# A change to a kernel

A Trainium2 kernel in Tile. Each change is traced through the code before it is run; then its result is given, and at the end why.

## The inputs

From the reference program:

~~~python
D_MODEL = 1024
BATCH = 1
SEQ = 1024
DEPTH = 2
N_MIXERS = 2
N_META = 16
N_HEADS = 16
QK_NOPE_DIM = 64
QK_ROPE_DIM = 32
QK_HEAD_DIM = QK_NOPE_DIM + QK_ROPE_DIM
V_HEAD_DIM = 64
Q_LORA_RANK = 384
KV_LORA_RANK = 256
ROPE_THETA = 10000.0
Q_BLOCK = 128
POOL_WINDOWS = (2, 4, 8, 16)
N_POOL_GROUPS = len(POOL_WINDOWS)
POOL_GROUP_DIM = D_MODEL // N_POOL_GROUPS
D_FF = 2816
CONV_WIDTH = 3
NORM_EPS = 1e-6
N_MLA_LAYERS = len(range(0, DEPTH, N_MIXERS))
N_POOL_LAYERS = DEPTH - N_MLA_LAYERS
kernel_name = "hybrid_mla_multiscale_pool_convffn"
_drawn_inputs = setup_inputs
def setup_inputs(seed: int = 0) -> dict:
    key = jax.random.key(seed)
    ks = jax.random.split(key, 24)
    f32 = jnp.float32
    def nrm(k, shape, fan_in):
        return jax.random.normal(k, shape, f32) * (fan_in ** -0.5)
    def gain(k, shape, s=0.05):
        return 1.0 + s * jax.random.normal(k, shape, f32)
    return {
        "x": jax.random.normal(ks[0], (BATCH, SEQ, D_MODEL), f32),
        "meta_tokens": jax.random.normal(ks[1], (N_META, D_MODEL), f32),
        "norm_mix_pre": gain(ks[2], (DEPTH, D_MODEL)),
        "norm_mix_post": gain(ks[3], (DEPTH, D_MODEL)),
        "norm_ffn_pre": gain(ks[4], (DEPTH, D_MODEL)),
        "norm_ffn_post": gain(ks[5], (DEPTH, D_MODEL)),
        "mla_w_dqkv": nrm(ks[6], (N_MLA_LAYERS, D_MODEL, Q_LORA_RANK + KV_LORA_RANK + QK_ROPE_DIM), D_MODEL),
        "mla_q_norm": gain(ks[7], (N_MLA_LAYERS, Q_LORA_RANK)),
        "mla_w_uq": nrm(ks[8], (N_MLA_LAYERS, Q_LORA_RANK, N_HEADS * QK_HEAD_DIM), Q_LORA_RANK),
        "mla_kv_norm": gain(ks[9], (N_MLA_LAYERS, KV_LORA_RANK)),
        "mla_w_ukv": nrm(ks[10], (N_MLA_LAYERS, KV_LORA_RANK, N_HEADS * (QK_NOPE_DIM + V_HEAD_DIM)), KV_LORA_RANK),
        "mla_w_o": nrm(ks[11], (N_MLA_LAYERS, N_HEADS * V_HEAD_DIM, D_MODEL), N_HEADS * V_HEAD_DIM),
        "pool_w_group": nrm(ks[12], (N_POOL_LAYERS, N_POOL_GROUPS, POOL_GROUP_DIM, POOL_GROUP_DIM), POOL_GROUP_DIM),
        "pool_scale": gain(ks[13], (N_POOL_LAYERS, D_MODEL), 0.1),
        "ffn_w_up": nrm(ks[14], (DEPTH, D_MODEL, 2 * D_FF), D_MODEL),
        "ffn_conv_w": nrm(ks[15], (DEPTH, CONV_WIDTH, 2 * D_FF), CONV_WIDTH),
        "ffn_conv_b": 0.01 * jax.random.normal(ks[16], (DEPTH, 2 * D_FF), f32),
        "ffn_w_down": nrm(ks[17], (DEPTH, D_FF, D_MODEL), D_FF),
    }
def setup_inputs(seed=0):
    import zlib
    import numpy as np
    out = dict(_drawn_inputs(seed))
    spreads = {}
    factors = {'ffn_conv_b': 5.211}
    for name, (base, spread) in spreads.items():
        noise = np.random.default_rng([zlib.crc32(name.encode()), seed]).standard_normal(out[name].shape)
        drawn = base * np.exp(spread * noise) if base else spread * noise
        out[name] = __import__('jax').numpy.asarray(drawn.astype(out[name].dtype))
    for name, factor in factors.items():
        out[name] = (out[name] * factor).astype(out[name].dtype)
    return out
~~~

## The kernel

This version passes the check below.

~~~python
from contextlib import ExitStack
import numpy as np
import concourse.bacc as bacc
import concourse.bass as bass
import concourse.tile as tile
from concourse import mybir
from concourse.bass_utils import run_bass_kernel_spmd
from concourse.masks import make_identity
F32 = mybir.dt.float32
F32R = mybir.dt.float32r
I32 = mybir.dt.int32
ALU = mybir.AluOpType
AF = mybir.ActivationFunctionType
AX = mybir.AxisListType
PSUM = bass.MemoryType.PSUM
NMETA, SEQ, D = 16, 1024, 1024
T = NMETA + SEQ
KD = D // 128
NH, DN, DR, DV = 16, 64, 32, 64
QL, KL = 384, 256
DFF = 2816
NJ = DFF // 128
JH = NJ // 2
CH = 260
HALF = 2 * CH
QT = 116
VE = 5
NQT = 9
EPS = 1e-6
SCALE = float((DN + DR) ** -0.5)
NEG = -3.0e38
G_MIXPRE, G_MIXPOST, G_FFNPRE, G_FFNPOST = 0, 16, 32, 48
G_QN, G_KVN, G_PS = 64, 67, 69
G_CONV = 77
G_CNT = G_CONV + 2 * 2 * NJ * 4
NPAR = G_CNT + 64
class Kern:
    def __init__(self, ctx, tc, io):
        self.ctx, self.tc, self.nc, self.io = ctx, tc, tc.nc, io
    def split(self, src, hi, lo, hi_eng="act", lo_eng="pool"):
        nc = self.nc
        if hi_eng == "act":
            nc.scalar.copy(hi, src)
        elif hi_eng == "pool":
            nc.gpsimd.tensor_scalar(hi, src, 1.0, 0.0, op0=ALU.mult, op1=ALU.add)
        else:
            nc.vector.tensor_copy(hi, src)
        eng = nc.gpsimd if lo_eng == "pool" else nc.vector
        eng.tensor_tensor(lo, src, hi.bitcast(F32), op=ALU.subtract)
    def par(self, col, n=1):
        return self.params[:, col:col + n]
    def inv_rms(self, accs, dim, rpool, tag):
        return self.inv_rms_b(self.inv_rms_a(accs, dim), len(accs), rpool, tag, 2)
    def inv_rms_a(self, accs, dim):
        nc = self.nc
        n = 4 * len(accs)
        ps = self.psum.tile([128, 512], F32, tag=self.sttag, bufs=2 if self.sttag == "st" else None, name="ps_st")
        for c, acc in enumerate(accs):
            for i in range(4):
                nc.tensor.matmul(ps[:65, 4 * c + i:4 * c + i + 1], acc[:, 65 * i:65 * i + 65],
                                 self.ones, start=True, stop=True)
        sm = self.small
        v = sm.tile([65, 8], F32, tag="nv", name="nv")
        nc.vector.tensor_scalar(v[:, :n], ps[:65, :n], 1.0 / dim, EPS, op0=ALU.mult, op1=ALU.add)
        yi = sm.tile([65, 8], I32, tag="ny", name="nyi")
        nc.vector.tensor_scalar(yi[:, :n], v[:, :n].bitcast(I32), -0.5, float(0x5F3759DF),
                                op0=ALU.mult, op1=ALU.add)
        y = yi[:, :n].bitcast(F32)
        for _ in range(3):
            a = sm.tile([65, 8], F32, tag="na", name="na")
            nc.vector.tensor_tensor(a[:, :n], y, y, op=ALU.mult)
            b = sm.tile([65, 8], F32, tag="nb", name="nb")
            nc.vector.scalar_tensor_tensor(b[:, :n], a[:, :n], -0.5, v[:, :n], op0=ALU.mult, op1=ALU.mult)
            y2 = sm.tile([65, 8], F32, tag="ny", name="ny")
            nc.vector.scalar_tensor_tensor(y2[:, :n], b[:, :n], 1.5, y, op0=ALU.add, op1=ALU.mult)
            y = y2[:, :n]
        return y
    def inv_rms_b(self, y, nch, rpool, tag, bufs):
        nc = self.nc
        R = rpool.tile([128, CH * nch], F32, tag=tag, name="R", bufs=bufs)
        for c in range(nch):
            pb = self.psum.tile([128, 512], F32, tag=self.sttag, bufs=2 if self.sttag == "st" else None, name="ps_bc")
            for i in range(4):
                q = 4 * c + i
                nc.tensor.matmul(pb[:, 65 * i:65 * i + 65], y[:, q:q + 1].broadcast_to([65, 128]),
                                 self.ident[:65, :65], start=True, stop=True)
            nc.scalar.copy(R[:, c * CH:(c + 1) * CH], pb[:, :CH])
        return R
    def run(self):
        ctx, tc, nc, io = self.ctx, self.tc, self.nc, self.io
        const = ctx.enter_context(tc.tile_pool(name="const", bufs=1))
        self.small = ctx.enter_context(tc.tile_pool(name="small", bufs=4))
        self.ident = const.tile([128, 128], F32, name="ident")
        make_identity(nc, self.ident)
        self.ones = const.tile([128, 1], F32, name="ones")
        nc.vector.memset(self.ones, 1.0)
        self.params = const.tile([128, NPAR], F32, name="params")
        self.halo = const.tile([128, 2 * NJ, 2], F32, name="halo")
        self.phalo = const.tile([128, KD, 16], F32, name="phalo")
        self.mla()
        self.dense()
    def mla(self):
        tc, nc, io = self.tc, self.nc, self.io
        with ExitStack() as es:
            lat = es.enter_context(tc.tile_pool(name="lat", bufs=1))
            self.ckv = [[lat.tile([128, T], F32R, name=f"ckv{x}{k}") for k in range(2)] for x in "hl"]
            self.cq = [[lat.tile([128, T], F32R, name=f"cq{x}{k}") for k in range(3)] for x in "hl"]
            self.ropec = lat.tile([128, T], F32, name="ropec")
            self.ropes = lat.tile([128, T], F32, name="ropes")
            self.kt = [[lat.tile([96, T], F32R, name=f"k{x}{i}") for x in "hl"] for i in range(4)]
            self.latent()
            self.attention()
    def latent(self):
        tc, nc, io = self.tc, self.nc, self.io
        with ExitStack() as es:
            wp = es.enter_context(tc.tile_pool(name="wd", bufs=1, reuse_waits="tile"))
            xp = es.enter_context(tc.tile_pool(name="xp", bufs=2, reuse_waits="tile"))
            self.psum = es.enter_context(tc.tile_pool(name="psd", bufs=6, space=PSUM))
            self.sttag = "st"
            NW = 736
            wh, wl = [], []
            for k in range(KD):
                wh.append(wp.tile([128, NW], F32R, name=f"wdh{k}"))
                wl.append(wp.tile([128, 640], F32R, name=f"wdl{k}"))
            for c in range(4):
                cs = slice(c * CH, (c + 1) * CH)
                xt, xh, xl = [], [], []
                for k in range(KD):
                    xt.append(xp.tile([128, CH], F32, tag="xt", name="xt", bufs=12))
                    xh.append(xp.tile([128, CH], F32R, tag="xh", name="xh", bufs=14))
                    xl.append(xp.tile([128, CH], F32R, tag="xl", name="xl", bufs=14))
                    nc.sync.dma_start(xt[k], io["x"][:, k, cs])
                    if c == 0:
                        if k == 0:
                            nc.scalar.dma_start(self.params, io["params"])
                        wr = xp.tile([128, 672], F32, tag="wr", name="wr", bufs=3)
                        nc.sync.dma_start(wr, io["w_dqkv"][k])
                        nc.scalar.copy(wh[k][:, 0:672], wr)
                        nc.vector.tensor_tensor(wl[k], wr[:, 0:640], wh[k][:, 0:640].bitcast(F32), op=ALU.subtract)
                        nc.vector.tensor_tensor(wh[k][:, 672:704], wr[:, 640:672],
                                                wh[k][:, 640:672].bitcast(F32), op=ALU.subtract)
                    g = self.par(G_MIXPRE + k)
                    nc.scalar.activation(xh[k], xt[k], AF.Copy, scale=g)
                    nc.vector.scalar_tensor_tensor(xl[k], xt[k], g, xh[k].bitcast(F32),
                                                   op0=ALU.mult, op1=ALU.subtract)
                if c == 0:
                    nc.scalar.dma_start(self.ropec, io["rope"][0])
                    nc.scalar.dma_start(self.ropes, io["rope"][1])
                acc = xp.tile([128, CH], F32, tag="acc", name="acc")
                for k in range(KD):
                    sq = xp.tile([128, CH], F32, tag="sq", name="sq")
                    nc.scalar.activation(acc if k == 0 else sq, xt[k], AF.Square)
                    if k:
                        nc.gpsimd.tensor_tensor(acc, acc, sq, op=ALU.add)
                outs = [("kv", 0), ("kv", 1), ("r", 0), ("q", 0), ("q", 1), ("q", 2)]
                pst = {}
                def mm(o, k):
                    kind, m = o
                    st, sp = k == 0, k == KD - 1
                    if k == 0:
                        pst[o] = self.psum.tile([128, 512], F32, tag="ps", name="ps_d")
                    ps = pst[o]
                    if kind == "r":
                        nc.tensor.matmul(ps[:64, :CH], wh[k][:, 640:704], xh[k], start=st, stop=False)
                        nc.tensor.matmul(ps[:64, :CH], wh[k][:, 640:704], xl[k], start=False, stop=sp)
                        return
                    f = (384 if kind == "kv" else 0) + 128 * m
                    nc.tensor.matmul(ps[:, :CH], wh[k][:, f:f + 128], xh[k], start=st, stop=False)
                    nc.tensor.matmul(ps[:, :CH], wh[k][:, f:f + 128], xl[k], start=False, stop=False)
                    nc.tensor.matmul(ps[:, :CH], wl[k][:, f:f + 128], xh[k], start=False, stop=sp)
                if c == 0:
                    for k in range(KD):
                        for o in outs:
                            mm(o, k)
                R = self.inv_rms([acc], D, xp, "R")
                if c:
                    for o in outs:
                        for k in range(KD):
                            mm(o, k)
                for kind, n, dst, gcol in (("kv", 2, self.ckv, G_KVN), ("q", 3, self.cq, G_QN)):
                    cf = xp.tile([128, n, CH], F32, tag="c" + kind, name="c" + kind, bufs=1)
                    acc2 = xp.tile([128, CH], F32, tag="acc" + kind, name="acc2")
                    for m in range(n):
                        nc.vector.tensor_tensor(cf[:, m], pst[(kind, m)][:, :CH], R, op=ALU.mult)
                        sq = xp.tile([128, CH], F32, tag="sq", name="sq")
                        nc.scalar.activation(acc2 if m == 0 else sq, cf[:, m], AF.Square)
                        if m:
                            nc.gpsimd.tensor_tensor(acc2, acc2, sq, op=ALU.add)
                    R2 = self.inv_rms([acc2], 128 * n, xp, "R2" + kind)
                    for m in range(n):
                        nc.vector.scalar_tensor_tensor(cf[:, m], cf[:, m], self.par(gcol + m), R2,
                                                       op0=ALU.mult, op1=ALU.mult)
                        self.split(cf[:, m], dst[0][m][:, cs], dst[1][m][:, cs])
                    if kind == "kv":
                        ps = pst[("r", 0)]
                        r0 = xp.tile([32, CH], F32, tag="r0", name="r0")
                        r1 = xp.tile([32, CH], F32, tag="r1", name="r1")
                        nc.scalar.copy(r0, ps[32:64, :CH])
                        nc.vector.tensor_tensor(r0, ps[0:32, :CH], r0, op=ALU.add)
                        nc.vector.tensor_tensor(r0, r0, R[:32], op=ALU.mult)
                        nc.vector.stream_shuffle(r1, r0, [(i + 16) % 32 for i in range(32)])
                        nc.vector.tensor_tensor(r0, r0, self.ropec[:32, cs], op=ALU.mult)
                        nc.gpsimd.tensor_tensor(r1, r1, self.ropes[:32, cs], op=ALU.mult)
                        nc.vector.tensor_tensor(r0, r0, r1, op=ALU.add)
                        rh = xp.tile([32, CH], F32R, tag="rh", name="rh")
                        rl = xp.tile([32, CH], F32R, tag="rl", name="rl")
                        self.split(r0, rh, rl)
                        for i in range(4):
                            nc.sync.dma_start(self.kt[i][0][64:96, cs].bitcast(F32), rh.bitcast(F32))
                            nc.sync.dma_start(self.kt[i][1][64:96, cs].bitcast(F32), rl.bitcast(F32))
    QB = [(0, 348), (348, 348), (696, 344)]
    def attention(self):
        tc, nc, io = self.tc, self.nc, self.io
        with ExitStack() as es:
            ap = es.enter_context(tc.tile_pool(name="ap", bufs=2, reuse_waits="tile"))
            self.ap = ap
            self.pss = es.enter_context(tc.tile_pool(name="pss", bufs=4, space=PSUM, reuse_waits="tile"))
            self.pst = es.enter_context(tc.tile_pool(name="pst", bufs=2, space=PSUM, reuse_waits="tile"))
            self.psp = es.enter_context(tc.tile_pool(name="psp", bufs=2, space=PSUM, reuse_waits="tile"))
            self.mask = ap.tile([QT, 464], F32, name="mask", bufs=1)
            nc.sync.dma_start(self.mask, io["mask"])
            self.qt, self.vt, self.qr = {}, {}, {}
            self.proj_group(0)
            self.proj_pair(0)
            self.proj_v(0, 0, NQT)
            pend = None
            for h in range(NH):
                for b in range(3):
                    P = self.scores(h, b)
                    if pend is not None:
                        ins = self.values(*pend)
                        if h and h % 4 == 0 and b == 0:
                            with tc.issue_after(ins):
                                self.proj_v(h // 4, VE, NQT)
                    pend = (h, b, P)
                if h % 2 == 0 and h + 2 < NH:
                    if (h + 2) % 4 == 0:
                        self.proj_group((h + 2) // 4)
                    self.proj_pair(h // 2 + 1)
                    if (h + 2) % 4 == 0:
                        self.proj_v((h + 2) // 4, 0, VE)
            self.values(*pend)
    def wload(self, src, n, v=""):
        nc, ap = self.nc, self.ap
        w = 512 if v else 384
        r = ap.tile([128, 512], F32, tag="war", name="war")
        hi = ap.tile([128, w], F32R, tag="wah" + v, name="wah", bufs=1 if v else 2)
        lo = ap.tile([128, w], F32R, tag="wal" + v, name="wal", bufs=1 if v else 2)
        nc.sync.dma_start(r[:, :n], src)
        self.split(r[:, :n], hi[:, :n], lo[:, :n])
        return hi, lo
    def proj3(self, ps, pairs, n):
        nc = self.nc
        last = len(pairs) - 1
        for i, (wh, wl, xh, xl) in enumerate(pairs):
            nc.tensor.matmul(ps, wh, xh, start=i == 0, stop=False)
            nc.tensor.matmul(ps, wh, xl, start=False, stop=False)
            nc.tensor.matmul(ps, wl, xh, start=False, stop=i == last)
    def proj_group(self, g):
        nc, io, ap = self.nc, self.io, self.ap
        hi, lo = self.wload(io["w_uqr"][g], 384)
        for x in range(4):
            self.qt[4 * g + x] = None
        self.qr[g] = []
        for (q0, qn) in self.QB:
            ps = self.psp.tile([128, 512], F32, tag="pp", name="ps_qr")
            self.proj3(ps[:, :qn], [(hi[:, 128 * k:128 * k + 128], lo[:, 128 * k:128 * k + 128],
                                     self.cq[0][k][:, q0:q0 + qn], self.cq[1][k][:, q0:q0 + qn])
                                    for k in range(3)], qn)
            t0 = ap.tile([128, 348], F32, tag="rt0", name="rt0", bufs=1)
            t1 = ap.tile([128, 348], F32, tag="rt1", name="rt1", bufs=1)
            nc.scalar.copy(t0[:, :qn], ps[:, :qn])
            nc.vector.stream_shuffle(t1[:, :qn], t0[:, :qn], [(i + 16) % 32 for i in range(32)])
            nc.gpsimd.tensor_tensor(t0[:, :qn], t0[:, :qn], self.ropec[:, q0:q0 + qn], op=ALU.mult)
            nc.gpsimd.tensor_tensor(t1[:, :qn], t1[:, :qn], self.ropes[:, q0:q0 + qn], op=ALU.mult)
            nc.vector.tensor_tensor(t0[:, :qn], t0[:, :qn], t1[:, :qn], op=ALU.add)
            rh = ap.tile([128, 348], F32R, tag="rqh", name="rqh", bufs=3)
            rl = ap.tile([128, 348], F32R, tag="rql", name="rql", bufs=3)
            self.split(t0[:, :qn], rh[:, :qn], rl[:, :qn])
            self.qr[g].append((rh, rl))
    def proj_v(self, g, j0, j1):
        nc, io, ap = self.nc, self.io, self.ap
        if j0 == 0:
            self.wv = self.wload(io["w_uv"][g], 512, "v")
            self.vt[g] = []
        hi, lo = self.wv
        for j in range(j0, j1):
            t0, n = j * QT, min(QT, T - j * QT)
            ps = self.psp.tile([128, 512], F32, tag="pp", name="ps_v")
            self.proj3(ps[:n, :256], [(self.ckv[0][k][:, t0:t0 + n], self.ckv[1][k][:, t0:t0 + n],
                                       hi[:, 256 * k:256 * k + 256], lo[:, 256 * k:256 * k + 256])
                                      for k in range(2)], 256)
            v = ap.tile([QT, 4, 2, 64], F32R, tag="v", name="v", bufs=14)
            pv = ps[:n, :256].rearrange("p (h d) -> p h d", d=64)
            nc.scalar.copy(v[:n, :, 0], pv)
            nc.vector.tensor_tensor(v[:n, :, 1], pv, v[:n, :, 0].bitcast(F32), op=ALU.subtract)
            self.vt[g].append(v)
    def proj_pair(self, p):
        nc, io, ap = self.nc, self.io, self.ap
        for kind, nk, src in (("k", 2, self.ckv), ("q", 3, self.cq)):
            hi, lo = self.wload(io["w_uk" if kind == "k" else "w_uqn"][p], 128 * nk)
            if kind == "q":
                for x in range(2):
                    self.qt[2 * p + x] = [ap.tile([96, T], F32R, tag="q" + y, name="q" + y, bufs=3) for y in "hl"]
            for bi, (q0, qn) in enumerate(self.QB):
                ps = self.psp.tile([128, 512], F32, tag="pp", name="ps_qk")
                self.proj3(ps[:, :qn], [(hi[:, 128 * k:128 * k + 128], lo[:, 128 * k:128 * k + 128],
                                         src[0][k][:, q0:q0 + qn], src[1][k][:, q0:q0 + qn])
                                        for k in range(nk)], qn)
                for x in range(2):
                    h = 2 * p + x
                    th, tl = self.kt[h % 4] if kind == "k" else self.qt[h]
                    nc.scalar.copy(th[:64, q0:q0 + qn], ps[64 * x:64 * x + 64, :qn])
                    nc.vector.tensor_tensor(tl[:64, q0:q0 + qn], ps[64 * x:64 * x + 64, :qn],
                                            th[:64, q0:q0 + qn].bitcast(F32), op=ALU.subtract)
                    if kind == "q":
                        r = 32 * (h % 4)
                        rh, rl = self.qr[h // 4][bi]
                        nc.sync.dma_start(th[64:96, q0:q0 + qn].bitcast(F32), rh[r:r + 32, :qn].bitcast(F32))
                        nc.sync.dma_start(tl[64:96, q0:q0 + qn].bitcast(F32), rl[r:r + 32, :qn].bitcast(F32))
    KCH = [[(0, 116)], [(0, 232)], [(0, 348)], [(0, 464)], [(0, 256), (256, 324)], [(0, 348), (348, 348)],
           [(0, 406), (406, 406)], [(0, 464), (464, 464)], [(0, 348), (348, 348), (696, 344)]]
    def scores(self, h, b):
        nc, ap, sm = self.nc, self.ap, self.small
        qh, ql = self.qt[h]
        kh, kl = self.kt[h % 4]
        res = []
        for i in range(3 * b, 3 * b + 3):
            q0, n = i * QT, min(QT, T - i * QT)
            chunks = self.KCH[i]
            nchk = len(chunks)
            P = ap.tile([QT, T], F32, tag="P", name="P", bufs=5)
            mx = sm.tile([QT, 4], F32, tag="mx", name="mx")
            pss = []
            for ci, (c0, cn) in enumerate(chunks):
                ps = self.pss.tile([128, 512], F32, tag="s", name="ps_s")
                w = max(cn, 256)
                qs, ks = slice(q0, q0 + n), slice(c0, c0 + w)
                nc.tensor.matmul(ps[:n, :w], qh[:, qs], kh[:, ks], start=True, stop=False)
                nc.tensor.matmul(ps[:n, :w], ql[:, qs], kh[:, ks], start=False, stop=False)
                nc.tensor.matmul(ps[:n, :w], qh[:, qs], kl[:, ks], start=False, stop=True)
                pss.append(ps)
                if ci < nchk - 1:
                    nc.vector.reduce_max(mx[:n, ci:ci + 1], ps[:n, :cn], axis=AX.X)
            if nchk == 3:
                nc.vector.tensor_tensor(mx[:n, 1:2], mx[:n, 0:1], mx[:n, 1:2], op=ALU.max)
            o = 464 - cn if n == QT else 116
            nc.vector.tensor_tensor_reduce(
                out=ps[:n, :cn], in0=ps[:n, :cn], in1=self.mask[:n, o:o + cn], op0=ALU.add, op1=ALU.max,
                scale=1.0, scalar=mx[:n, nchk - 2:nchk - 1] if nchk > 1 else NEG, accum_out=mx[:n, 3:4])
            nm = sm.tile([QT, 1], F32, tag="nm", name="nm")
            nc.vector.tensor_scalar(nm[:n], mx[:n, 3:4], -SCALE, None, op0=ALU.mult)
            es = sm.tile([QT, 4], F32, tag="es", name="es")
            for ci, (c0, cn) in enumerate(chunks):
                nc.scalar.activation(P[:n, c0:c0 + cn], pss[ci][:n, :cn], AF.Exp, bias=nm[:n], scale=SCALE,
                                     accum_out=es[:n, ci:ci + 1])
            if nchk > 1:
                nc.vector.reduce_sum(es[:n, 3:4], es[:n, :nchk], axis=AX.X)
            rs = sm.tile([QT, 1], F32, tag="rs", name="rs")
            nc.vector.reciprocal(rs[:n], es[:n, 3:4] if nchk > 1 else es[:n, 0:1])
            nk = min(T, (i + 1) * QT)
            nc.gpsimd.tensor_scalar(P[:n, :nk], P[:n, :nk], rs[:n], 1.0, op0=ALU.mult, op1=ALU.mult)
            res.append((P, n))
        return res
    def values(self, h, b, P):
        nc, ap = self.nc, self.ap
        q0, qn = self.QB[b]
        po = self.psp.tile([128, 512], F32, tag="pp", name="ps_o")
        last = 3 * b + 2
        for j in range(last + 1):
            k0, kn = j * QT, min(QT, T - j * QT)
            pt = self.pst.tile([128, 512], F32, tag="t", name="ps_t")
            d = max(j - 3 * b, 0)
            for x in range(d, 3):
                Pi, n = P[x]
                nc.tensor.transpose(pt[:kn, x * QT:x * QT + n], Pi[:n, k0:k0 + kn], self.ident[:n, :n])
            th = ap.tile([QT, 348], F32R, tag="pth", name="pth", bufs=7)
            tl = ap.tile([QT, 348], F32R, tag="ptl", name="ptl", bufs=7)
            e0 = d * QT
            r0 = 0 if d == 0 else qn - 256
            if e0 > r0:
                nc.gpsimd.memset(th[:kn, r0:e0].bitcast(F32), 0.0)
                nc.gpsimd.memset(tl[:kn, r0:e0].bitcast(F32), 0.0)
            nc.scalar.copy(th[:kn, e0:qn], pt[:kn, e0:qn])
            nc.vector.tensor_tensor(tl[:kn, e0:qn], pt[:kn, e0:qn], th[:kn, e0:qn].bitcast(F32), op=ALU.subtract)
            v = self.vt[h // 4][j][:kn, h % 4].rearrange("p x d -> p (x d)")
            nc.tensor.matmul(po[:, r0:qn], v, th[:kn, r0:qn], start=j == 0, stop=False)
            ins = nc.tensor.matmul(po[:, r0:qn], v, tl[:kn, r0:qn], start=False, stop=j == last)
        o = ap.tile([64, 348], F32, tag="o", name="o")
        nc.scalar.copy(o[:, :qn], po[64:128, :qn])
        nc.vector.tensor_tensor(o[:, :qn], po[0:64, :qn], o[:, :qn], op=ALU.add)
        nc.sync.dma_start(self.io["o"][64 * h:64 * h + 64, q0:q0 + qn], o[:, :qn])
        return getattr(ins, "ins", ins)
    def dense(self):
        tc, nc, io, ctx = self.tc, self.nc, self.io, self.ctx
        P = lambda name, bufs, **kw: ctx.enter_context(tc.tile_pool(name=name, bufs=bufs, reuse_waits="tile", **kw))
        self.wp, self.ab, self.hp, self.gp = P("wp", 4), P("ab", 1), P("hp", 1), P("gp", 1)
        self.fp, self.up, self.tp = P("fp", 8), P("up", 3), P("tp", 4)
        self.psum = P("psf", 8, space=PSUM)
        self.sttag = "ps"
        self.H, self.A, self.bg = {}, {}, []
        O = [self.wo_load(hf) for hf in range(2)]
        F, acc = self.wo(0, O[0])
        self.bg.append(self.after_mixer(0, F, acc, 0, True))
        F, acc = self.wo(1, O[1])
        self.drain()
        self.bg.append(self.after_mixer(1, F, acc, 0, False))
        for L in range(2):
            self.L = L
            for hf in range(2):
                Fa = None
                for part in range(2):
                    G = self.ffn_up(hf, part)
                    self.drain()
                    if part == 1 and hf == 0:
                        self.bg.append(self.pre(1, L))
                    if part == 1 and hf == 1 and L == 0:
                        self.bg.append(self.pre(0, 1))
                    F, acc = self.ffn_down(part, G, Fa)
                    Fa = F
                    self.drain()
                self.bg.append(self.after_ffn(hf, F, acc, L))
        self.drain()
    def tick(self):
        while self.bg:
            try:
                next(self.bg[0])
                return
            except StopIteration:
                self.bg.pop(0)
    def drain(self):
        while self.bg:
            self.tick()
    def after_mixer(self, hf, F, acc, L, pre):
        acc = yield from self.post(hf, F, acc, G_MIXPOST + 8 * L)
        yield from self.ffn_norm(hf, acc)
        if pre:
            yield from self.pre(hf, L)
    def after_ffn(self, hf, F, acc, L):
        nc = self.nc
        self.hload(hf, self.io["h"])
        acc = yield from self.post(hf, F, acc, G_FFNPOST + 8 * L, last=L == 1)
        if L == 1:
            return
        R = yield from self.inv_rms_steps(acc, "Rp")
        F, acc = yield from self.poolmix(hf, R)
        yield from self.after_mixer(hf, F, acc, 1, False)
    def ffn_norm(self, hf, acc):
        self.Rffn[hf] = yield from self.inv_rms_steps(acc, f"Rf{hf}")
    def inv_rms_steps(self, acc, tag):
        st = self.inv_rms_a([acc[:, :CH], acc[:, CH:]], D)
        yield
        R = self.inv_rms_b(st, 2, self.tp, tag, 1)
        yield
        return R
    def hload(self, hf, src):
        self.H[hf] = []
        for k in range(KD):
            h = self.hp.tile([128, HALF], F32, tag=f"H{k}", name="H")
            self.nc.sync.dma_start(h, src[:, k, hf * HALF:(hf + 1) * HALF])
            self.H[hf].append(h)
    def wo_load(self, hf):
        nc, io = self.nc, self.io
        hs = slice(hf * HALF, (hf + 1) * HALF)
        pool, tag = ((self.ab, "a"), (self.gp, "g"))[hf]
        oh, ol = [], []
        for k in range(KD):
            r = self.wp.tile([128, 1024], F32, tag="wr", name="or", bufs=3)
            nc.sync.dma_start(r[:, :HALF], io["o"][128 * k:128 * k + 128, hs])
            hi = pool.tile([128, HALF], F32R, tag=f"{tag}h{k}", name="oh")
            lo = pool.tile([128, HALF], F32R, tag=f"{tag}l{k}", name="ol")
            self.split(r[:, :HALF], hi, lo, lo_eng="dve")
            oh.append(hi)
            ol.append(lo)
        return oh, ol
    def wtile(self, src, nk, pool=False):
        nc = self.nc
        n = 128 * nk
        r = self.wp.tile([128, 1024], F32, tag="wr", name="wr", bufs=3)
        if pool:
            hi = self.wp.tile([128, 512], F32R, tag="pwh", name="pwh", bufs=1)
            lo = self.wp.tile([128, 512], F32R, tag="pwl", name="pwl", bufs=1)
        else:
            hi = self.wp.tile([128, 1024], F32R, tag="wh", name="wh")
            lo = self.wp.tile([128, 1024], F32R, tag="wl", name="wl")
        nc.sync.dma_start(r[:, :n], src)
        self.split(r[:, :n], hi[:, :n], lo[:, :n])
        return [(hi[:, 128 * k:128 * k + 128], lo[:, 128 * k:128 * k + 128]) for k in range(nk)]
    def mm_half(self, W, xh, xl, k0=0, nk=None, ps=None):
        nc = self.nc
        if ps is None:
            ps = [self.psum.tile([128, 512], F32, tag="ps", name="ps_m") for _ in range(2)]
        last = (nk or len(W)) - 1
        cs = [slice(c * CH, (c + 1) * CH) for c in range(2)]
        for i, (wh, wl) in enumerate(W):
            k = k0 + i
            for c in range(2):
                nc.tensor.matmul(ps[c][:, :CH], wh, xh[k][:, cs[c]], start=k == 0, stop=False)
            for c in range(2):
                nc.tensor.matmul(ps[c][:, :CH], wh, xl[k][:, cs[c]], start=False, stop=False)
            for c in range(2):
                nc.tensor.matmul(ps[c][:, :CH], wl, xh[k][:, cs[c]], start=False, stop=k == last)
        return ps
    def addsq(self, acc, t):
        nc = self.nc
        if acc is None:
            acc = self.tp.tile([128, HALF], F32, tag="acc", name="acc", bufs=2)
            nc.scalar.activation(acc, t, AF.Square)
        else:
            sq = self.tp.tile([128, HALF + 16], F32, tag="tc", name="sq")
            nc.scalar.activation(sq[:, :HALF], t, AF.Square)
            nc.vector.tensor_tensor(acc, acc, sq[:, :HALF], op=ALU.add)
        return acc
    def wo(self, hf, O):
        nc, io = self.nc, self.io
        if hf == 0:
            self.Rffn = {}
            self.hload(0, io["x"])
        F, acc = [], None
        for m in range(KD):
            ps = self.mm_half(self.wtile(io["w_o"][m], KD), *O)
            f = self.fp.tile([128, HALF], F32, tag="F", name="F")
            for c in range(2):
                nc.scalar.copy(f[:, c * CH:(c + 1) * CH], ps[c][:, :CH])
            F.append(f)
            acc = self.addsq(acc, f)
            self.tick()
        if hf == 0:
            return F, acc
        self.drain()
        self.hload(1, io["x"])
        return F, acc
    def post(self, hf, F, acc, gcol, last=False):
        nc = self.nc
        R = yield from self.inv_rms_steps(acc, "Rp")
        acc = None
        for k in range(KD):
            nc.vector.scalar_tensor_tensor(F[k], F[k], self.par(gcol + k), R, op0=ALU.mult, op1=ALU.mult)
            h = self.H[hf][k]
            nc.vector.tensor_tensor(h, h, F[k], op=ALU.add)
            if last:
                nc.sync.dma_start(self.io["out"][:, k, hf * HALF:(hf + 1) * HALF], h)
            else:
                acc = self.addsq(acc, h)
            if k % 4 == 3:
                yield
        return acc
    def pre(self, hf, L):
        nc = self.nc
        R = self.Rffn[hf]
        ah, al = [], []
        self.A[hf] = ah, al
        for k in range(KD):
            h = self.H[hf][k]
            t = self.tp.tile([128, HALF + 16], F32, tag="tc", name="ta")
            nc.vector.scalar_tensor_tensor(t[:, :HALF], h, self.par(G_FFNPRE + 8 * L + k), R,
                                           op0=ALU.mult, op1=ALU.mult)
            hi = self.ab.tile([128, HALF], F32R, tag=f"ah{k}", name="ah")
            lo = self.ab.tile([128, HALF], F32R, tag=f"al{k}", name="al")
            self.split(t[:, :HALF], hi, lo, lo_eng="dve")
            ah.append(hi)
            al.append(lo)
            nc.sync.dma_start(self.io["h"][:, k, hf * HALF:(hf + 1) * HALF], h)
            if k % 2 == 1:
                yield
    def ffn_up(self, hf, part):
        nc, io, L = self.nc, self.io, self.L
        ah, al = self.A[hf]
        gh, gl = [], []
        for jj in range(JH):
            j = part * JH + jj
            cv = []
            for gv in range(2):
                idx = gv * NJ + j
                ps = self.mm_half(self.wtile(io["w_up"][L, j, :, gv], KD), ah, al)
                u = self.up.tile([128, HALF + 2], F32, tag=f"u{gv}", name="u", bufs=3 - gv)
                if hf == 0:
                    nc.gpsimd.memset(u[:, 0:2], 0.0)
                else:
                    nc.gpsimd.tensor_scalar(u[:, 0:2], self.halo[:, idx], 1.0, 0.0, op0=ALU.mult, op1=ALU.add)
                for c in range(2):
                    nc.scalar.copy(u[:, 2 + c * CH:2 + (c + 1) * CH], ps[c][:, :CH])
                if hf == 0:
                    nc.gpsimd.tensor_scalar(self.halo[:, idx], u[:, HALF:HALF + 2], 1.0, 0.0,
                                            op0=ALU.mult, op1=ALU.add)
                p0 = G_CONV + (L * 2 * NJ + idx) * 4
                c = self.tp.tile([128, HALF], F32, tag="t", name="cv")
                nc.vector.tensor_scalar(c, u[:, 2:HALF + 2], self.par(p0 + 2), self.par(p0 + 3),
                                        op0=ALU.mult, op1=ALU.add)
                nc.vector.scalar_tensor_tensor(c, u[:, 1:HALF + 1], self.par(p0 + 1), c, op0=ALU.mult, op1=ALU.add)
                nc.vector.scalar_tensor_tensor(c, u[:, 0:HALF], self.par(p0), c, op0=ALU.mult, op1=ALU.add)
                cv.append(c)
                if gv == 0:
                    nc.scalar.activation(c, c, AF.Silu)
                    self.tick()
            nc.vector.tensor_tensor(cv[0], cv[0], cv[1], op=ALU.mult)
            hi = self.gp.tile([128, HALF], F32R, tag=f"gh{jj}", name="gh")
            lo = self.gp.tile([128, HALF], F32R, tag=f"gl{jj}", name="gl")
            self.split(cv[0], hi, lo, lo_eng="dve")
            gh.append(hi)
            gl.append(lo)
            self.tick()
        return gh, gl
    def ffn_down(self, part, G, F):
        nc, io, L = self.nc, self.io, self.L
        gh, gl = G
        out, acc = [], None
        src = lambda m, k0, nk: self.wtile(io["w_down"][L, part, m, :, k0:k0 + nk], nk)
        early = {}
        for m in range(2):
            early[m] = self.mm_half(src(m, 0, 6), gh, gl, 0, JH)
        for m in range(KD):
            ps = early[m] if m in early else self.mm_half(src(m, 0, 6), gh, gl, 0, JH)
            self.mm_half(src(m, 6, 5), gh, gl, 6, JH, ps)
            if F is None:
                f = self.fp.tile([128, HALF], F32, tag="F", name="F")
                for c in range(2):
                    nc.scalar.copy(f[:, c * CH:(c + 1) * CH], ps[c][:, :CH])
            else:
                f = F[m]
                for c in range(2):
                    cs = slice(c * CH, (c + 1) * CH)
                    nc.vector.tensor_tensor(f[:, cs], ps[c][:, :CH], f[:, cs], op=ALU.add)
                acc = self.addsq(acc, f)
            out.append(f)
            self.tick()
        return out, acc
    def poolmix(self, hf, R):
        nc, io = self.nc, self.io
        F, acc = [], None
        for g in range(4):
            win = 2 << g
            xh, xl = [], []
            for kk in range(2):
                k = 2 * g + kk
                a = self.tp.tile([128, HALF + 16], F32, tag="tc", name="pa")
                if hf == 0:
                    nc.gpsimd.memset(a[:, :16], 0.0)
                else:
                    nc.gpsimd.tensor_scalar(a[:, :16], self.phalo[:, k], 1.0, 0.0, op0=ALU.mult, op1=ALU.add)
                nc.vector.scalar_tensor_tensor(a[:, 16:], self.H[hf][k], self.par(G_MIXPRE + 8 + k), R,
                                               op0=ALU.mult, op1=ALU.mult)
                if hf == 0:
                    nc.gpsimd.tensor_scalar(self.phalo[:, k], a[:, HALF:HALF + 16], 1.0, 0.0,
                                            op0=ALU.mult, op1=ALU.add)
                s = a
                for l in range(g + 1):
                    d = 1 << l
                    lo, hi = 2 * d - 1, HALF + 16
                    n = self.tp.tile([128, HALF + 16], F32, tag="tc", name="psm")
                    nc.vector.tensor_tensor(n[:, lo:hi], s[:, lo:hi], s[:, lo - d:hi - d], op=ALU.add)
                    s = n
                mx = self.tp.tile([128, HALF + 16], F32, tag="tc", name="pmx")
                nc.vector.scalar_tensor_tensor(mx[:, 16:], s[:, 16:], 1.0 / win, a[:, 16:],
                                               op0=ALU.mult, op1=ALU.subtract)
                if hf == 0:
                    nc.vector.tensor_tensor(mx[:, 16:32], s[:, 16:32], self.par(G_CNT + 16 * g, 16), op=ALU.mult)
                    nc.vector.tensor_tensor(mx[:, 16:32], mx[:, 16:32], a[:, 16:32], op=ALU.subtract)
                hi_ = self.tp.tile([128, HALF], F32R, tag="xh", name="xh", bufs=2)
                lo_ = self.tp.tile([128, HALF], F32R, tag="xl", name="xl", bufs=2)
                self.split(mx[:, 16:], hi_, lo_, lo_eng="dve")
                xh.append(hi_)
                xl.append(lo_)
            W = self.wtile(io["w_pool"][g], 4, True)
            yield
            for m in range(2):
                ps = self.mm_half([W[2 * kk + m] for kk in range(2)], xh, xl)
                f = self.fp.tile([128, HALF], F32, tag="F", name="F")
                for c in range(2):
                    nc.scalar.activation(f[:, c * CH:(c + 1) * CH], ps[c][:, :CH], AF.Copy,
                                         scale=self.par(G_PS + 2 * g + m))
                F.append(f)
                acc = self.addsq(acc, f)
            yield
        return F, acc
def _layout(inp):
    f = lambda n: np.asarray(inp[n], dtype=np.float32)
    c = np.ascontiguousarray
    h = np.concatenate([f("meta_tokens"), f("x")[0]], axis=0)
    a = {"x": c(h.T.reshape(KD, 128, T).transpose(1, 0, 2))}
    a["w_dqkv"] = c(f("mla_w_dqkv")[0].reshape(KD, 128, 672))
    uq = f("mla_w_uq")[0].reshape(3, 128, NH, 96)
    a["w_uqn"] = c(uq[..., :64].reshape(3, 128, 8, 128).transpose(2, 1, 0, 3)).reshape(8, 128, 384)
    a["w_uqr"] = c(uq[..., 64:].reshape(3, 128, 4, 128).transpose(2, 1, 0, 3)).reshape(4, 128, 384)
    ukv = f("mla_w_ukv")[0].reshape(2, 128, NH, 128)
    a["w_uk"] = c(ukv[..., :64].reshape(2, 128, 8, 128).transpose(2, 1, 0, 3)).reshape(8, 128, 256)
    a["w_uv"] = c(ukv[..., 64:].reshape(2, 128, 4, 256).transpose(2, 1, 0, 3)).reshape(4, 128, 512)
    a["w_o"] = c(f("mla_w_o")[0].reshape(KD, 128, KD, 128).transpose(2, 1, 0, 3)).reshape(KD, 128, 1024)
    a["w_up"] = c(f("ffn_w_up").reshape(2, KD, 128, 2, NJ, 128).transpose(0, 4, 2, 3, 1, 5)).reshape(2, NJ, 128, 2, 1024)
    a["w_down"] = c(f("ffn_w_down").reshape(2, 2, JH, 128, KD, 128).transpose(0, 1, 4, 3, 2, 5))
    a["w_pool"] = c(f("pool_w_group")[0].reshape(4, 2, 128, 256).transpose(0, 2, 1, 3)).reshape(4, 128, 512)
    cols = lambda v: np.asarray(v, np.float32).reshape(-1, 128).T
    par = [cols(f(n)) for n in ("norm_mix_pre", "norm_mix_post", "norm_ffn_pre", "norm_ffn_post")]
    par += [cols(f("mla_q_norm")), cols(f("mla_kv_norm")), cols(f("pool_scale"))]
    cw, cb = f("ffn_conv_w"), f("ffn_conv_b")
    conv = np.concatenate([cw, cb[:, None]], axis=1).reshape(2, 4, 2 * NJ, 128)
    par.append(conv.transpose(3, 0, 2, 1).reshape(128, -1))
    t = np.arange(1, 17, dtype=np.float32)
    cnt = np.concatenate([np.float32(1) / np.minimum(t, np.float32(2 << g)) for g in range(4)])
    par.append(np.broadcast_to(cnt[None], (128, 64)))
    a["params"] = c(np.concatenate(par, axis=1).astype(np.float32))
    e = np.arange(0, DR, 2, dtype=np.float32) / np.float32(DR)
    inv = (np.float32(1) / np.power(np.float32(10000.0), e)).astype(np.float32)
    ang = (np.arange(T, dtype=np.float32)[:, None] * inv[None]).astype(np.float64)
    cos, sin = np.cos(ang).T, np.sin(ang).T
    a["rope"] = c(np.stack([np.tile(np.concatenate([cos, cos]), (4, 1)),
                            np.tile(np.concatenate([-sin, sin]), (4, 1))]).astype(np.float32))
    r, q = np.arange(QT)[:, None], np.arange(464)[None]
    a["mask"] = c(np.where(q <= 348 + r, 0.0, NEG).astype(np.float32))
    return a
def kernel(**inputs):
    arrays = _layout(inputs)
    nc = bacc.Bacc("TRN2", target_bir_lowering=False, num_devices=1)
    io = {n: nc.dram_tensor("in_" + n, a.shape, F32, kind="ExternalInput").ap() for n, a in arrays.items()}
    io["out"] = nc.dram_tensor("out", (128, KD, T), F32, kind="ExternalOutput").ap()
    io["h"] = nc.dram_tensor("resid", (128, KD, T), F32).ap()
    io["o"] = nc.dram_tensor("heads", (NH * DV, T), F32).ap()
    with tile.TileContext(nc) as tc, ExitStack() as ctx:
        Kern(ctx, tc, io).run()
    r = run_bass_kernel_spmd(nc, [{"in_" + n: a for n, a in arrays.items()}], core_ids=[0])
    o = r.results[0]["out"]
    return np.ascontiguousarray(o.transpose(2, 1, 0).reshape(T, D)[NMETA:][None])
~~~

## The check

Each version is built for the chip and then run in the instruction-level simulator with its race detector on. The run must end, and the outputs must be finite and agree with the reference within bounds. A version can fail by a data race, a semaphore race, a deadlock, NaN or inf, wrong values, a read of memory that it has not written, or a refusal by the build. The simulator fills memory that was never written with NaN and refuses most reads of bytes that still belong to an earlier tile. Tile gives a tile its slot at its first write; tiles of one tag take their slots in the order in which the code first writes them, while other ready work may be reordered; a deadlock over slots is found when the kernel is built. The race detector takes semaphore waits and drains, with what follows from them, as order. Queue order serves between TensorE's matmuls and transposes, except in the row-tile case below; on another engine it does not order a compute instruction's write after an earlier compute instruction's read, whatever the distance. It also counts as data races, when nothing orders them, two engines on one PSUM bank and 32-partition quadrant, reads included; two matmuls from different row tiles of one tiling mode into one bank and quadrant; and two Pool instructions in which different Q7 cores both read or both write the same 16 partitions, the cores being counted from each operand's start partition. A wait on an engine's compute instruction covers its earlier compute instructions. Most reads of SBUF or PSUM bytes last written under another tensor's name are refused, padding included.

## Change 1, to the kernel above

~~~diff
--- before.py
+++ after.py
@@ -54,7 +54,7 @@
     def inv_rms_a(self, accs, dim):
         nc = self.nc
         n = 4 * len(accs)
-        ps = self.psum.tile([128, 512], F32, tag=self.sttag, bufs=2 if self.sttag == "st" else None, name="ps_st")
+        ps = self.psum.tile([128, 512], F32, tag="st", bufs=self.nst, name="ps_st")
         for c, acc in enumerate(accs):
             for i in range(4):
                 nc.tensor.matmul(ps[:65, 4 * c + i:4 * c + i + 1], acc[:, 65 * i:65 * i + 65],
@@ -79,7 +79,7 @@
         nc = self.nc
         R = rpool.tile([128, CH * nch], F32, tag=tag, name="R", bufs=bufs)
         for c in range(nch):
-            pb = self.psum.tile([128, 512], F32, tag=self.sttag, bufs=2 if self.sttag == "st" else None, name="ps_bc")
+            pb = self.psum.tile([128, 512], F32, tag="st", bufs=self.nst, name="ps_bc")
             for i in range(4):
                 q = 4 * c + i
                 nc.tensor.matmul(pb[:, 65 * i:65 * i + 65], y[:, q:q + 1].broadcast_to([65, 128]),
@@ -116,7 +116,7 @@
             wp = es.enter_context(tc.tile_pool(name="wd", bufs=1, reuse_waits="tile"))
             xp = es.enter_context(tc.tile_pool(name="xp", bufs=2, reuse_waits="tile"))
             self.psum = es.enter_context(tc.tile_pool(name="psd", bufs=6, space=PSUM))
-            self.sttag = "st"
+            self.nst = 2
             NW = 736
             wh, wl = [], []
             for k in range(KD):
@@ -396,8 +396,8 @@
         P = lambda name, bufs, **kw: ctx.enter_context(tc.tile_pool(name=name, bufs=bufs, reuse_waits="tile", **kw))
         self.wp, self.ab, self.hp, self.gp = P("wp", 4), P("ab", 1), P("hp", 1), P("gp", 1)
         self.fp, self.up, self.tp = P("fp", 8), P("up", 3), P("tp", 4)
-        self.psum = P("psf", 8, space=PSUM)
-        self.sttag = "ps"
+        self.psum = P("psf", 7, space=PSUM)
+        self.nst = 1
         self.H, self.A, self.bg = {}, {}, []
         O = [self.wo_load(hf) for hf in range(2)]
         F, acc = self.wo(0, O[0])
@@ -448,7 +448,9 @@
     def ffn_norm(self, hf, acc):
         self.Rffn[hf] = yield from self.inv_rms_steps(acc, f"Rf{hf}")
     def inv_rms_steps(self, acc, tag):
+        yield
         st = self.inv_rms_a([acc[:, :CH], acc[:, CH:]], D)
+        yield
         yield
         R = self.inv_rms_b(st, 2, self.tp, tag, 1)
         yield
@@ -501,7 +503,7 @@
             for c in range(2):
                 nc.tensor.matmul(ps[c][:, :CH], wl, xh[k][:, cs[c]], start=False, stop=k == last)
         return ps
-    def addsq(self, acc, t):
+    def addsq(self, acc, t, eng=None):
         nc = self.nc
         if acc is None:
             acc = self.tp.tile([128, HALF], F32, tag="acc", name="acc", bufs=2)
@@ -509,7 +511,7 @@
         else:
             sq = self.tp.tile([128, HALF + 16], F32, tag="tc", name="sq")
             nc.scalar.activation(sq[:, :HALF], t, AF.Square)
-            nc.vector.tensor_tensor(acc, acc, sq[:, :HALF], op=ALU.add)
+            (eng or nc.vector).tensor_tensor(acc, acc, sq[:, :HALF], op=ALU.add)
         return acc
     def wo(self, hf, O):
         nc, io = self.nc, self.io
@@ -525,6 +527,7 @@
             F.append(f)
             acc = self.addsq(acc, f)
             self.tick()
+            self.tick()
         if hf == 0:
             return F, acc
         self.drain()
@@ -537,12 +540,12 @@
         for k in range(KD):
             nc.vector.scalar_tensor_tensor(F[k], F[k], self.par(gcol + k), R, op0=ALU.mult, op1=ALU.mult)
             h = self.H[hf][k]
-            nc.vector.tensor_tensor(h, h, F[k], op=ALU.add)
+            nc.gpsimd.tensor_tensor(h, h, F[k], op=ALU.add)
             if last:
                 nc.sync.dma_start(self.io["out"][:, k, hf * HALF:(hf + 1) * HALF], h)
             else:
                 acc = self.addsq(acc, h)
-            if k % 4 == 3:
+            if k % 2 == 1:
                 yield
         return acc
     def pre(self, hf, L):
@@ -648,7 +651,7 @@
                     d = 1 << l
                     lo, hi = 2 * d - 1, HALF + 16
                     n = self.tp.tile([128, HALF + 16], F32, tag="tc", name="psm")
-                    nc.vector.tensor_tensor(n[:, lo:hi], s[:, lo:hi], s[:, lo - d:hi - d], op=ALU.add)
+                    (nc.gpsimd if l == kk else nc.vector).tensor_tensor(n[:, lo:hi], s[:, lo:hi], s[:, lo - d:hi - d], op=ALU.add)
                     s = n
                 mx = self.tp.tile([128, HALF + 16], F32, tag="tc", name="pmx")
                 nc.vector.scalar_tensor_tensor(mx[:, 16:], s[:, 16:], 1.0 / win, a[:, 16:],
~~~

### Trace

1. The diff, in order.
 - `inv_rms_a`, `inv_rms_b`: the PSUM tiles `ps_st` and `pb` always use tag "st" with `bufs=self.nst`.
 - `latent`: `self.nst = 2` replaces `self.sttag`.
 - `dense`: pool "psf" goes from 8 to 7 buffers, and `self.nst = 1`.
 - `inv_rms_steps`: one extra `yield` before part a and one after it.
 - `addsq`: a new `eng=None` parameter.
 - `wo`: a second `self.tick()` per m.
 - `post`: `h = h + F[k]` moves from VectorE to GpSimd, and the yield comes every 2 k instead of every 4.
 - `poolmix`: the window add with `l == kk` moves to GpSimd.

2. Names. `self.sttag` had readers only in the two `inv_rms` tile calls, and both are replaced. `self.nst` is set in `latent` right after its pool opens, before `self.inv_rms([acc], D, xp, "R")`. It is set again in `dense` before `wo`. `attention` never calls `inv_rms`. No stale name remains.

3. PSUM space. In `latent`, "ps" has 6 slots and "st" has 2, so 8 banks, as before. In `dense`, "ps" has 7 and "st" has 1, so 8 tiles of 128 x 512 fp32, each one 2 KiB bank. The Trainium skill's PSUM page gives 8 banks per partition, so it fits exactly. The latent and attention pools sit in ExitStacks closed before `dense` opens its own. No SBUF tile is added or enlarged.

4. Can one "st" slot lock up? One call writes `ps_st` (8 single-column matmuls), then `v` reads it on VectorE, its only reader. `pb` for c=0 needs y, which comes after `v`, and is read by the `nc.scalar.copy` into R. `pb` for c=1 follows that copy. Each release depends only on earlier code. Two calls cannot overlap, because only `bg[0]` advances and `yield from` runs one norm at a time. The slot passes strictly from reader to next writer, so bank accesses by TensorE, VectorE and ScalarE follow data or release waits.

5. Does y survive the extra yields? It lies in tag "ny" of `small`, 4 buffers: `nyi` and three `y2`. No other `inv_rms` runs between part a and part b, so no fifth "ny" tile is requested. Its accessors, the broadcast matmuls of part b, hold it anyway.

6. Slots in `wo(1)`, where a release depends on later code. F has 8 slots, all holding `wo(0)`'s F0. F1[m] needs F0[m] released, and F0[m] is last read in `post`. The generator by ticks: #1 reaches the new first yield; #2 runs part a; #3 passes the second new yield; #4 runs part b; #5 does k=0,1; #6 k=2,3; #7 k=4,5; #8 k=6,7. With two ticks per m, #5 and #6 fall at the end of m=2, and #7 and #8 at the end of m=3.
 The copy into F1[0] therefore waits for F0[0], whose readers are coded two trips later. Held meanwhile: ps pairs of m=0,1,2, which is 6 of 7 slots. Does `post` need anything stuck behind them? Part a needs acc0, complete since `wo(0)`, and the separate "st" slot. Part b needs y and "Rp". The F0[k] reads need R, the params and H[0], which was loaded in `wo(0)`. None needs a "ps", "tc" or "F" slot. F0[0] is released and F1[0] proceeds.

7. Tags "tc" and "acc" in the same stretch. "tc" (4 slots) first writes run sq(m=1), sq(m=2), then `post`'s sq for k=1..3, then sq(m=3) and k=4..7. sq(m=1) needs F1[1], hence F0[1]'s stt and Pool add, neither of which touches "tc". sq(m=3) needs F0[3], read at #6. "acc" has 2 slots: acc0, acc1, then `post`'s acc takes acc0's slot, freed by part a. acc1's first write needs F1[0], which step 6 frees. No cycle appears.

8. Remaining ticks of `wo(1)`: second norm #9 to #12, `pre(0)` about four more, so about 16 to 17 steps against 16 ticks. `self.drain()` precedes `hload(1)`, which reuses the single-buffer H{k} tags, so `pre(0)`'s reads and its stores to `io["h"]` are coded first. `pre(0)` takes "ah"/"al" from the `ab` pool, last used by O[0] in `wo(0)`; O[1] sits in `gp`.

9. FFN background work. `after_ffn` for L=0 grows to about 4+4+4+8+4+4+4 = 32 steps, against 22 ticks in one `ffn_up` (11 jj, two each). The rest runs in `self.drain()` right after `G = self.ffn_up(hf, part)`, before `pre` is pushed and before `ffn_down` takes F tiles. `self.Rffn`, `self.H` and `self.A` are thus set before their readers. `hload` still runs in the generator's first step, ahead of the new yield.

10. "ps" at 7. `ffn_down` holds two early pairs (4 tiles), finishes m=0 and m=1, then takes a pair per m; 4 is below 7. `poolmix` pairs fall between `ffn_up` pairs and depend only on earlier code, since F slots come from `post` reads coded before. An odd slot count lets pairs straddle the wrap, harmless because each tile is its own bank.

11. GpSimd add in `post`. Operands h and F[k] are fp32 SBUF over 128 partitions, 520 elements; GpSimd may read these, having no PSUM operand. F[k] comes from the VectorE stt just before, a cross-engine dependency for which Tile adds the wait. The later readers on other engines (ACT square, VectorE stt in `pre` and `poolmix`, DMA to `out` or `h`) take h from Pool likewise. In-place output matches in0 exactly, element for element, and every core stays on its own 16 partitions.

12. GpSimd add in `poolmix`. kk=0 moves l=0; kk=1 moves l=1, which exists for g at least 1. For l=0, d=1: writes n[1:536], reads a[1:536] and a[0:535]; a[0:16] comes from the Pool memset or phalo copy, the rest from VectorE. For l=1, d=2: writes [3:536], reads s[3:536] and s[1:534], all written by l=0. For g=3 the final l=3 starts at 15, and `s[:, 16:]` is covered. Input and output are different tiles. Live "tc" tiles are a, s, n, and later mx: at most 4. The Pool write after a Pool read of a reused slot is ordered by the tile's release. Both operands start at partition 0, so no other core's partitions are touched.

13. `addsq(eng=...)`: every caller omits `eng`, so `eng or nc.vector` stays VectorE. Nothing changes.

14. Weighing. The riskiest new access is the single shared "st" bank together with the F slots whose release is coded later in `wo(1)`. Giving the norm its own tag and reading F0[k] without any "ps" or "tc" slot closes it. The moved adds keep ranges and fp32 arithmetic. No fault was found; the forecast is a pass, with slot scheduling the residual doubt.

Verdict before the run: it passes the check (chance of passing: 90 in 100).

### Result

The version passed the check.

## Why change 1 passed

A near version deadlocked:

~~~text
DeadlockException: Deadlock detected!
Tile u_10792 (needed by I-10793, InstMemset from kernel.py::580) is waiting for a slot of tag 'u1' of pool 'up' (bufs=2); all of that tag's slots are held by u_10467, u_10634.
Tile u_10872 (needed by I-10873, InstMemset from kernel.py::580) is waiting for a slot of tag 'u0' of pool 'up' (bufs=3); all of that tag's slots are held by u_10401, u_10568, u_10717.
Tile H_10329 (needed by I-10330, InstDMACopy from kernel.py::462) is waiting for a slot of tag 'H0' of pool 'hp' (bufs=1); all of that tag's slots are held by H_9140.
[cut]
~~~

From that version to this one:

~~~diff
--- before.py
+++ after.py
@@ -55,5 +55,5 @@
         nc = self.nc
         n = 4 * len(accs)
-        ps = self.psum.tile([128, 512], F32, tag=self.sttag, bufs=2 if self.sttag == "st" else None, name="ps_st")
+        ps = self.psum.tile([128, 512], F32, tag="st", bufs=self.nst, name="ps_st")
         for c, acc in enumerate(accs):
             for i in range(4):
@@ -80,5 +80,5 @@
         R = rpool.tile([128, CH * nch], F32, tag=tag, name="R", bufs=bufs)
         for c in range(nch):
-            pb = self.psum.tile([128, 512], F32, tag=self.sttag, bufs=2 if self.sttag == "st" else None, name="ps_bc")
+            pb = self.psum.tile([128, 512], F32, tag="st", bufs=self.nst, name="ps_bc")
             for i in range(4):
                 q = 4 * c + i
@@ -117,5 +117,5 @@
             xp = es.enter_context(tc.tile_pool(name="xp", bufs=2, reuse_waits="tile"))
             self.psum = es.enter_context(tc.tile_pool(name="psd", bufs=6, space=PSUM))
-            self.sttag = "st"
+            self.nst = 2
             NW = 736
             wh, wl = [], []
@@ -397,6 +397,6 @@
         self.wp, self.ab, self.hp, self.gp = P("wp", 4), P("ab", 1), P("hp", 1), P("gp", 1)
         self.fp, self.up, self.tp = P("fp", 8), P("up", 3), P("tp", 4)
-        self.psum = P("psf", 8, space=PSUM)
-        self.sttag = "ps"
+        self.psum = P("psf", 7, space=PSUM)
+        self.nst = 1
         self.H, self.A, self.bg = {}, {}, []
         O = [self.wo_load(hf) for hf in range(2)]
@@ -527,4 +527,5 @@
             F.append(f)
             acc = self.addsq(acc, f)
+            self.tick()
             self.tick()
         if hf == 0:
~~~

The fragile place is `wo(1)`. All 8 "F" slots still hold `wo(0)`'s tiles, so each copy into a new `f` waits for `post` to read the old one, and `post` first needs R from `inv_rms_b`.

The near version has one `self.tick()` per m and takes `ps_st` and `pb` from tag "ps", 8 slots. With `inv_rms_steps` at four ticks, part b is coded after m=3. By then the "ps" tag has given out the pairs of m=0 to 3, 8 tiles, the last reusing the slot `ps_st` freed. Every slot waits for an F copy, the copy for `post`, `post` for R, and R for a "ps" slot for `pb`: a cycle.

The printed part of the message names only followers. `H_10329` is likely `hload(1, ...)`, waiting for `H_9140` of `hload(0, ...)`, which stalled `post` still has to read; the held u tiles wait for matmuls that need "ps" slots and the output of `pre(0)`, which is coded after that `post`. The "ps" entry is likely in the cut part.

Here `tag="st", bufs=self.nst` takes `pb` out of that queue, and the second tick puts part b after m=1 and the first `post` reads after m=2, with 6 of 7 "ps" slots held. Either alone would likely suffice (not run). The deciding rule, slots granted in first-write order, is the check's; the counts come from the code.

The trace in hindsight. The forecast was right. Step 6 decided it: it counted the ticks, placed the first F reads after m=2, found 6 of 7 "ps" slots held, and asked whether `post` needs anything behind them. Step 4 supplied the other half, that the single "st" slot passes only from earlier reader to later writer. The result settles the doubt left in step 14 about slot scheduling: the build found no cycle. It says nothing about the chip.

To carry over. When a deferred generator gains yields or shares a PSUM tag with the foreground loop, count how many of that tag's slots are held by tiles whose release depends on the generator's own later steps, at each trip where the generator asks for one.
